# Output staging in a batched attention-weights × V kernel: head groups packed in pairs into wider slots, with matching product layout, back copies, store batches and semaphore counts

A Trainium2 kernel in Tile, reviewed for correctness before it was run.

## The reference

~~~python
import numpy as np
def setup_inputs():
    batch, n_heads, seq, head_dim = 8, 12, 1024, 64
    return {
        "attn_weights": np.random.randn(batch, n_heads, seq, seq).astype(np.float32),
        "v": np.random.randn(batch, n_heads, seq, head_dim).astype(np.float32),
    }
def reference(attn_weights: np.ndarray, v: np.ndarray) -> np.ndarray:
    return np.einsum('bhqs,bhsd->bhqd', attn_weights, v).astype(np.float32)
import numpy as _np_drawn
_drawn = setup_inputs
def setup_inputs():
    _np_drawn.random.seed(5946337)
    return _drawn()
~~~

## The kernel before

This version passed the check below.

~~~python
from contextlib import ExitStack
import concourse.bass as bass
import concourse.tile as tile
from concourse import bass_utils, mybir
from concourse.bass import ds, ts
from concourse._compat import with_exitstack
@with_exitstack
def kernel_body(
    ctx: ExitStack,
    tc: tile.TileContext,
    attn_weights: bass.AP,
    v: bass.AP,
    out: bass.AP,
):
    nc = tc.nc
    fp32 = mybir.dt.float32
    bf16 = mybir.dt.bfloat16
    PE, DVE, ACT = (getattr(mybir.EngineType, x) for x in ("PE", "DVE", "Activation"))
    B, H, Q, S = attn_weights.shape
    D = v.shape[-1]
    NH = B * H
    P = 128
    VH = 4
    VP = P // VH
    G = Q // VP // 2
    GH = G // 2
    HP = P // 2
    KW = S // (2 * P)
    SB = S // P
    V8 = 2 * VH
    VB = S // (P // V8) // SB
    VR = 32
    NV = NH // VH
    NU = 2 * NV
    HELD_FROM = NV - 8
    BY_SYNC = NV - 4
    NO = 8 + 2
    V_SLOT = 4
    V_AT_ONCE = 4
    V_LOADS = {2: 2, **{q: V_AT_ONCE for q in range(V_AT_ONCE, NV, V_AT_ONCE)}}
    HALVED = NU - 2
    TOGETHER = 8
    BURSTS = {8: ((0, 8),), 16: ((8, 2), (10, 6))}
    ENDS = [2 * q + 2 for q in BURSTS] + [HALVED]
    WHOLE = [n - m for m, n in zip([0] + ENDS, ENDS)]
    def slot(q):
        return q % NO
    attn_q = attn_weights.rearrange("b (hq four) (p r) s -> (b hq) (four p) (r s)", four=VH, p=VP)
    out_q = out.rearrange("b (hq four) (p r) d -> (b hq) (four p) (r d)", four=VH, p=VP)
    out_h = out.rearrange("b h q d -> (b h) q d")
    def out_n(q, fours):
        return out_h[ds(q * VH, fours * VH)].rearrange(
            "(n four) (p r) d -> (four p) n (r d)", four=VH, p=VP
        )
    v_h = v.rearrange("b h q d -> (b h) q d")
    def v_n(q, fours):
        return v_h[ds(q * VH, fours * VH)].rearrange(
            "(n eight) (p r) d -> (eight p) n (r d)", eight=V8, p=P // V8
        )
    def on_dve(g):
        return g % 8 in (0, 2, 4, 5, 7)
    def count_of(g):
        return sum(on_dve(x) == on_dve(g) for x in range(g + 1))
    PER_DVE = sum(on_dve(g) for g in range(G))
    PER_ACT = G - PER_DVE
    sem = tc.alloc_semaphore
    sb = lambda name, shape, dt: nc.alloc_sbuf_tensor(name, shape, dt).ap()
    ident = sb("ident", [P, P], fp32)
    spread = sb("spread", [P, V8, P + VB - 1], bf16)
    abf = [sb(f"abf{i}", [P, G, S], bf16) for i in range(2)]
    at = sb("at", [P, G, KW, P, 2], bf16)
    vr = sb("vr", [P, V_AT_ONCE // 2, VB, SB * D], bf16)
    vbf = sb("vbf", [P, SB, VH, D], bf16)
    ot = sb("ot", [P, GH, P], fp32)
    osb = sb("osb", [P, NO, 2 * G, D], fp32)
    v32 = osb[:, V_SLOT].rearrange("p r d -> p (r d)")
    v_first = v_n(0, 2)[:, 0].rearrange("p (half x) -> p half x", half=2)
    vr_first = vr[:, 0].rearrange("p (half b) x -> p half (b x)", half=2)
    bank = [nc.alloc_psum_tensor(f"bank{i}", [P, 512], fp32).ap() for i in range(8)]
    pt = [b.rearrange("p (k j) -> p k j", k=KW) for b in bank[:4]]
    po = bank[4:6]
    px = bank[6:8]
    s_abf = [sem(f"s_abf{i}") for i in range(2)]
    s_second = {n: sem(f"s_second{n}") for n in range(HALVED, NU)}
    s_v0, s_v, s_cast = sem("s_v0"), sem("s_v"), sem("s_cast")
    s_osb = sem("s_osb")
    s_held, s_end = sem("s_held"), sem("s_end")
    s_t = {True: sem("s_t_dve"), False: sem("s_t_act")}
    s_sp, s_m = sem("s_sp"), sem("s_m")
    s_back = sem("s_back")
    s_cp = [sem(f"s_cp{g}") for g in range(G - 4)]
    s_last, s_ot, s_vbf = sem("s_last"), sem("s_ot"), sem("s_vbf")
    s_out, s_fin = sem("s_out"), sem("s_fin")
    s_const, s_vr = sem("s_const"), sem("s_vr")
    s_half, s_free = sem("s_half"), sem("s_free")
    nc.sync.dma_start(out=v32, in_=v_first[:, 0])
    with tc.tile_critical(sync_engine=mybir.EngineType.Pool, no_gpsimd_drain=True):
        pe = nc.tensor
        def transpose_g(a, g, n):
            if g >= 4:
                pe.wait_ge(s_cp[g - 4], n)
            words = a[:, g].bitcast(fp32).rearrange("p (c k) -> p k c", k=KW)
            for k in range(KW):
                last = pe.matmul(
                    out=pt[g % 4][:, k],
                    lhsT=words[:, k],
                    rhs=ident,
                    is_transpose=True,
                    start=(k == 0),
                    stop=(k == KW - 1),
                )
            last.then_inc(s_t[on_dve(g)])
        def spread_v(n, banks):
            for pair in ((0, 2), (1, 3)):
                for b in range(VB):
                    for h in pair:
                        j = n % 2 * VH + h
                        rows = ds(j * (P // V8) // VR * VR, VR)
                        last = pe.matmul(
                            out=banks[h],
                            lhsT=spread[rows, j, ds(VB - 1 - b, P)],
                            rhs=vr[rows, n // 2, b],
                            start=(b == 0),
                            stop=(b == VB - 1),
                        )
                        if b == VB - 1:
                            last.then_inc(s_sp)
        def transpose_back(parts=((0, 4, px[0]), (4, 4, px[1]))):
            for j0, jn, ps in parts:
                for j in range(jn):
                    last = pe.matmul(
                        out=ps[:, ds(j * P, P)],
                        lhsT=ot[:, j0 + j],
                        rhs=ident,
                        is_transpose=True,
                        start=(j == 0),
                        stop=(j == jn - 1),
                    )
                last.then_inc(s_back)
        def multiply(outs, h, half):
            n = 0
            for kw in range(KW):
                for par in range(2):
                    last = pe.matmul(
                        out=outs,
                        lhsT=vbf[:, 2 * kw + par, h],
                        rhs=at[:, ds(half * GH, GH), kw, ds(h * VP, VP), par],
                        start=(n == 0),
                        stop=(n == SB - 1),
                    )
                    n += 1
            return last
        def pe_unit(i, n, both, loaded, it):
            pe.wait_ge(*loaded)
            for g in range(G):
                if g == GH:
                    pe.wait_ge(s_half, n)
                transpose_g(abf[i], g, n)
            pe.wait_ge(s_ot, both)
            if i == 0:
                pe.wait_ge(s_vr, it)
                which = pe.snap((it - 1) % V_AT_ONCE)
                with pe.If(which > 1):
                    with pe.If(which > 2):
                        spread_v(3, po + px)
                    with pe.Else():
                        spread_v(2, po + px)
                with pe.Else():
                    with pe.If(which > 0):
                        spread_v(1, po + px)
                    with pe.Else():
                        spread_v(0, po + px)
                pe.wait_ge(s_vbf, it * 4)
            transpose_back()
            pe.wait_ge(s_last, both)
            for hp in range(2):
                for h in range(2):
                    for half in range(2):
                        outs = po[hp][ds(half * D, D), ds(h * GH * VP, GH * VP)]
                        last = multiply(outs, 2 * hp + h, half)
                last.then_inc(s_m)
        pe.wait_ge(s_const, 4)
        with nc.Fori(1, NV + 1, 1, engines=(PE,)) as it:
            loaded = pe.snap(it * 16)
            second = pe.snap(it * 2)
            first = pe.snap(second - 1)
            both = pe.snap(it * 4)
            pe_unit(0, first, pe.snap(both - 2), (s_abf[0], loaded), it)
            pe_unit(1, second, both, (s_abf[1], loaded), it)
        pe.wait_ge(s_ot, 2 * (NU + 1))
        transpose_back()
        def engine(dve):
            eng = nc.vector if dve else nc.scalar
            copy = nc.vector.tensor_copy if dve else nc.scalar.copy
            per = PER_DVE if dve else PER_ACT
            e = 0 if dve else 1
            def spread_copy(h, ps, count):
                eng.wait_ge(s_sp, count)
                copy(
                    out=vbf[:, :, h], in_=ps.rearrange("p (k d) -> p k d", k=SB)
                ).then_inc(s_vbf)
            def back_copy(rows, j0, jn, ps, count):
                eng.wait_ge(s_back, count)
                return copy(
                    out=rows.rearrange("p (half j) d -> p j half d", half=2)[:, ds(j0, jn)],
                    in_=ps[:, ds(0, jn * P)].rearrange("p (j half d) -> p j half d", half=2, d=D),
                )
            def rows_of(n):
                return osb[:, slot(n // 2), ds(n % 2 * G, G)]
            def back_copies(rows, count, free=None):
                if free is not None:
                    eng.wait_ge(s_free, free)
                for k in range(2):
                    last = back_copy(rows, 4 * k, 4, px[k], count + k + 1)
                last.then_inc(s_out)
            def copy_g(g, count):
                eng.wait_ge(s_t[dve], count)
                ins = copy(
                    out=at[:, g].rearrange("c k j two -> c (k j two)"),
                    in_=bank[g % 4].bitcast(bf16),
                )
                if g < G - 4:
                    ins.then_inc(s_cp[g])
                elif g == (G - 1 if dve else G - 2):
                    ins.then_inc(s_last)
            def product(count):
                eng.wait_ge(s_m, count)
                copy(
                    out=ot.rearrange("c j (h p) -> c h j p", h=VH)[:, ds(2 * e, 2)],
                    in_=po[e].rearrange("c (h j p) -> c h j p", h=2, j=GH),
                ).then_inc(s_ot)
            mine = [g for g in range(G) if on_dve(g) == dve]
            def unit(n, base, rows, free):
                of_t, of_sp, of_back, of_m = base
                for g in mine:
                    copy_g(g, of_t + (n * per + count_of(g)))
                if n % 2 == 0:
                    spread_copy(e, po[e], of_sp + (2 * n + 2 * e + 2))
                    spread_copy(2 + e, px[e], of_sp + (2 * n + 2 * e + 2))
                if not dve:
                    back_copies(rows, of_back + 2 * n, free)
                product(of_m + (2 * n + e + 1))
            un = 4
            with nc.Fori(1, NU // un + 1, 1, engines=(DVE if dve else ACT,)) as it:
                base = [eng.snap(it * (un * k) - un * k) for k in (per, 2, 2, 2)]
                if dve:
                    for n in range(un):
                        unit(n, base, None, None)
                else:
                    first = eng.snap((it * 2 - 2) % NO)
                    second = eng.snap((it * 2 - 1) % NO)
                    before = eng.snap((it * 2 + (NO - 3)) % NO)
                    free = eng.snap(it + 0)
                    for n, q in enumerate((before, first, first, second)):
                        rows = osb[:, ds(q, 1), ds((n - 1) % 2 * G, G)].rearrange(
                            "p one r d -> p (one r) d"
                        )
                        unit(n, base, rows, free if n == 1 else None)
            k = 1 - e
            back_copy(rows_of(NU - 1), 4 * k, 4, px[k], 2 * NU + k + 1).then_inc(s_fin)
        nc.vector.memset(ident, 0.0).then_inc(s_const)
        nc.vector.memset(spread, 0.0).then_inc(s_const)
        for h in range(2):
            nc.vector.memset(ot[:, :, ds(h * HP, HP)], 0.0).then_inc(s_ot)
        for half in range(2):
            part = ds(half * (SB * D * VB // 4), SB * D * VB // 4)
            last = nc.vector.tensor_copy(out=vr_first[:, 0, part], in_=v32[:, part])
        last.then_inc(s_cast)
        engine(True)
        engine(False)
        nc.scalar.wait_ge(s_held, 16 * (BY_SYNC - HELD_FROM) // 2)
        pool = nc.gpsimd
        def load_attn(n):
            pieces = [(0, G)] if n < HALVED else [(0, GH), (GH, GH)]
            for g0, gn in pieces:
                pool.dma_start(
                    out=abf[n % 2][:, ds(g0, gn)].rearrange("p g s -> p (g s)"),
                    in_=attn_q[n // 2][:, ds((n % 2 * G + g0) * S, gn * S)],
                ).then_inc(s_abf[n % 2] if g0 == 0 else s_second[n], 16)
        def load_v(q, fours):
            pool.dma_start(
                out=vr[:, ds(q % V_AT_ONCE // 2, fours // 2)].rearrange("p n b x -> p n (b x)"),
                in_=v_n(q, fours),
            ).then_inc(s_v, 16)
        def store(q, fours, eng, done):
            eng.wait_ge(s_out, 2 * (q + fours) + 1)
            at_slot = osb[:, ds(slot(q), fours)].rearrange("p n r d -> p n (r d)")
            eng.dma_start(
                out=out_n(q, fours), in_=at_slot,
                **({"single_packet": True} if eng is pool and fours == 2 else {}),
            ).then_inc(done, 16)
        def store_2(q):
            store(q, 2, pool, s_held)
        load_attn(0)
        pool.dma_start(out=vr_first[:, 1], in_=v_first[:, 1]).then_inc(s_v0, 16)
        load_attn(1)
        tc.wait_critical_data_deps()
        pool.wait_ge(s_const, 2)
        pool.affine_select(
            out=ident,
            in_=ident,
            compare_op=mybir.AluOpType.not_equal,
            fill=1.0,
            base=0,
            pattern=[[-1, P]],
            channel_multiplier=1,
        ).then_inc(s_const)
        pool.wait_ge(s_const, 3)
        pool.affine_select(
            out=spread,
            in_=spread,
            compare_op=mybir.AluOpType.not_equal,
            fill=1.0,
            base=VB - 1,
            pattern=[[-P, V8], [-1, P + VB - 1]],
            channel_multiplier=VB,
        ).then_inc(s_const)
        for n in range(NU - 2):
            q, i = n // 2, n % 2
            if i == 0 and q + 1 in V_LOADS:
                pool.wait_ge(s_sp, 4 * (q + 1))
                load_v(q + 1, V_LOADS[q + 1])
            pool.wait_ge(s_t[True], (n + 1) * PER_DVE)
            load_attn(n + 2)
            if i == 0 and q % TOGETHER == 0 and 0 < q <= HELD_FROM:
                for q0, fours in BURSTS[q]:
                    store(q0, fours, pool, s_osb)
        for q in range(HELD_FROM, BY_SYNC, 2):
            store_2(q)
        pool.drain()
        nc.sync.sem_inc(s_free, NO // 2)
        nc.sync.sem_inc(s_half, WHOLE[0])
        nc.sync.wait_ge(s_cast, 1)
        nc.sync.wait_ge(s_v0, 16)
        nc.sync.sem_inc(s_vr, 2)
        for k in range(1, NV // 2):
            stored = 2 * (k - 1)
            if stored in BURSTS:
                done = list(BURSTS).index(stored)
                nc.sync.wait_ge(s_osb, 16 * sum(len(BURSTS[x]) for x in BURSTS if x <= stored))
                nc.sync.sem_inc(s_free, TOGETHER // 2)
                nc.sync.sem_inc(s_half, WHOLE[done + 1])
            if 2 * k in V_LOADS:
                nc.sync.wait_ge(s_v, 16 * (1 + list(V_LOADS).index(2 * k)))
                nc.sync.sem_inc(s_vr, V_LOADS[2 * k])
        for n in range(HALVED, NU):
            nc.sync.wait_ge(s_second[n], 16)
            nc.sync.sem_inc(s_half)
        nc.sync.wait_ge(s_osb, 16 * sum(len(x) for x in BURSTS.values()))
        store(NV - 4, 2, nc.sync, s_end)
        store(NV - 2, 1, nc.sync, s_end)
        nc.sync.wait_ge(s_fin, 2)
        nc.sync.wait_ge(s_out, NU)
        nc.sync.dma_start(
            out=out_q[NV - 1], in_=osb[:, slot(NV - 1)].rearrange("p r d -> p (r d)")
        ).then_inc(s_end, 16)
        landed = nc.scalar.alloc_register("landed")
        nc.scalar.reg_mov(landed, 16 * 3)
    tc.keep_in_program_order(nc.scalar.wait_ge(s_end, nc.scalar.snap(landed)))
    tc.keep_in_program_order(nc.scalar.sem_inc(s_end, 1))
_INS = ['attn_weights', 'v']
_OUTS = [((8, 12, 1024, 64), 'float32')]
def kernel(**inputs):
    import numpy as _np
    import concourse.bacc as _bacc
    import concourse.tile as _tile
    from concourse import mybir as _mybir
    from concourse.bass_utils import run_bass_kernel_spmd as _run
    nc = _bacc.Bacc("TRN2", target_bir_lowering=False, num_devices=1)
    arrays, args = {}, []
    for name in _INS:
        a = _np.ascontiguousarray(inputs[name])
        if a.dtype.kind in "iu":
            a = a.astype(_np.int64)
        arrays[f"in_{name}_dram"] = a
        args.append(nc.dram_tensor(f"in_{name}_dram", a.shape, _mybir.dt.from_np(a.dtype), kind="ExternalInput").ap())
    for i, (shape, dtype) in enumerate(_OUTS):
        dt = _mybir.dt.from_np(_np.dtype(dtype))
        args.append(nc.dram_tensor(f"out_{i}_dram", shape, dt, kind="ExternalOutput").ap())
    with _tile.TileContext(nc) as tc:
        kernel_body(tc, *args)
    r = _run(nc, [arrays], core_ids=[0])
    got = tuple(r.results[0][f"out_{i}_dram"] for i in range(len(_OUTS)))
    return got[0]
~~~

## The change

The change lengthens the contiguous run that each partition writes to DRAM. Two groups of four heads now share one of five staging slots. Each partition holds 64 consecutive output rows of one of eight heads, so one store moves 16 KiB per partition instead of two runs of 8 KiB. To get there, the product copy splits the row index into `p` and `pp` while filling `ot`, and the copy back from PSUM moves each 64-partition half to its place. Store batches, slot indices and completion counts are redrawn for the paired slots, and the last two groups leave in one store.

~~~diff
--- before.py
+++ after.py
@@ -31,27 +31,25 @@
     VB = S // (P // V8) // SB
     VR = 32
     NV = NH // VH
     NU = 2 * NV
-    HELD_FROM = NV - 8
+    HELD_FROM = NV - 10
     BY_SYNC = NV - 4
     NO = 8 + 2
     V_SLOT = 4
     V_AT_ONCE = 4
     V_LOADS = {2: 2, **{q: V_AT_ONCE for q in range(V_AT_ONCE, NV, V_AT_ONCE)}}
     HALVED = NU - 2
-    TOGETHER = 8
-    BURSTS = {8: ((0, 8),), 16: ((8, 2), (10, 6))}
+    BURSTS = {8: ((0, 8),), 16: ((8, 2), (10, 4))}
     ENDS = [2 * q + 2 for q in BURSTS] + [HALVED]
     WHOLE = [n - m for m, n in zip([0] + ENDS, ENDS)]
     def slot(q):
-        return q % NO
+        return q % NO // 2
     attn_q = attn_weights.rearrange("b (hq four) (p r) s -> (b hq) (four p) (r s)", four=VH, p=VP)
-    out_q = out.rearrange("b (hq four) (p r) d -> (b hq) (four p) (r d)", four=VH, p=VP)
     out_h = out.rearrange("b h q d -> (b h) q d")
     def out_n(q, fours):
         return out_h[ds(q * VH, fours * VH)].rearrange(
-            "(n four) (p r) d -> (four p) n (r d)", four=VH, p=VP
+            "(n eight) (p r) d -> (eight p) n (r d)", eight=V8, p=P // V8
         )
     v_h = v.rearrange("b h q d -> (b h) q d")
     def v_n(q, fours):
         return v_h[ds(q * VH, fours * VH)].rearrange(
@@ -71,10 +69,10 @@
     at = sb("at", [P, G, KW, P, 2], bf16)
     vr = sb("vr", [P, V_AT_ONCE // 2, VB, SB * D], bf16)
     vbf = sb("vbf", [P, SB, VH, D], bf16)
     ot = sb("ot", [P, GH, P], fp32)
-    osb = sb("osb", [P, NO, 2 * G, D], fp32)
-    v32 = osb[:, V_SLOT].rearrange("p r d -> p (r d)")
+    osb = sb("osb", [P, NO // 2, 4 * G, D], fp32)
+    v32 = osb[:, V_SLOT // 2, ds(0, 2 * G)].rearrange("p r d -> p (r d)")
     v_first = v_n(0, 2)[:, 0].rearrange("p (half x) -> p half x", half=2)
     vr_first = vr[:, 0].rearrange("p (half b) x -> p half (b x)", half=2)
     bank = [nc.alloc_psum_tensor(f"bank{i}", [P, 512], fp32).ap() for i in range(8)]
     pt = [b.rearrange("p (k j) -> p k j", k=KW) for b in bank[:4]]
@@ -124,18 +122,18 @@
                             stop=(b == VB - 1),
                         )
                         if b == VB - 1:
                             last.then_inc(s_sp)
-        def transpose_back(parts=((0, 4, px[0]), (4, 4, px[1]))):
-            for j0, jn, ps in parts:
-                for j in range(jn):
+        def transpose_back():
+            for j0 in range(0, GH, 4):
+                for j in range(4):
                     last = pe.matmul(
-                        out=ps[:, ds(j * P, P)],
+                        out=px[j0 // 4][:, ds(j * P, P)],
                         lhsT=ot[:, j0 + j],
                         rhs=ident,
                         is_transpose=True,
                         start=(j == 0),
-                        stop=(j == jn - 1),
+                        stop=(j == 3),
                     )
                 last.then_inc(s_back)
         def multiply(outs, h, half):
             n = 0
@@ -198,21 +196,25 @@
                 eng.wait_ge(s_sp, count)
                 copy(
                     out=vbf[:, :, h], in_=ps.rearrange("p (k d) -> p k d", k=SB)
                 ).then_inc(s_vbf)
-            def back_copy(rows, j0, jn, ps, count):
+            def back_copy(rows, n, k, count):
                 eng.wait_ge(s_back, count)
-                return copy(
-                    out=rows.rearrange("p (half j) d -> p j half d", half=2)[:, ds(j0, jn)],
-                    in_=ps[:, ds(0, jn * P)].rearrange("p (j half d) -> p j half d", half=2, d=D),
-                )
-            def rows_of(n):
-                return osb[:, slot(n // 2), ds(n % 2 * G, G)]
-            def back_copies(rows, count, free=None):
+                for pp in range(2):
+                    last = copy(
+                        out=rows[ds(n // 2 % 2 * HP, HP), ds(pp * 2 * G + n % 2 * G, G)].rearrange(
+                            "p (half j) d -> p j half d", half=2
+                        )[:, ds(4 * k, 4)],
+                        in_=px[k][ds(pp * HP, HP)].rearrange(
+                            "p (j half d) -> p j half d", half=2, d=D
+                        ),
+                    )
+                return last
+            def back_copies(rows, n, count, free=None):
                 if free is not None:
                     eng.wait_ge(s_free, free)
                 for k in range(2):
-                    last = back_copy(rows, 4 * k, 4, px[k], count + k + 1)
+                    last = back_copy(rows, n, k, count + k + 1)
                 last.then_inc(s_out)
             def copy_g(g, count):
                 eng.wait_ge(s_t[dve], count)
                 ins = copy(
@@ -225,10 +227,10 @@
                     ins.then_inc(s_last)
             def product(count):
                 eng.wait_ge(s_m, count)
                 copy(
-                    out=ot.rearrange("c j (h p) -> c h j p", h=VH)[:, ds(2 * e, 2)],
-                    in_=po[e].rearrange("c (h j p) -> c h j p", h=2, j=GH),
+                    out=ot.rearrange("c j (pp h p) -> c h j pp p", pp=2, h=VH)[:, ds(2 * e, 2)],
+                    in_=po[e].rearrange("c (h j p pp) -> c h j pp p", h=2, j=GH, pp=2),
                 ).then_inc(s_ot)
             mine = [g for g in range(G) if on_dve(g) == dve]
             def unit(n, base, rows, free):
                 of_t, of_sp, of_back, of_m = base
@@ -237,28 +239,25 @@
                 if n % 2 == 0:
                     spread_copy(e, po[e], of_sp + (2 * n + 2 * e + 2))
                     spread_copy(2 + e, px[e], of_sp + (2 * n + 2 * e + 2))
                 if not dve:
-                    back_copies(rows, of_back + 2 * n, free)
+                    back_copies(rows, (n - 1) % un, of_back + 2 * n, free)
                 product(of_m + (2 * n + e + 1))
             un = 4
             with nc.Fori(1, NU // un + 1, 1, engines=(DVE if dve else ACT,)) as it:
                 base = [eng.snap(it * (un * k) - un * k) for k in (per, 2, 2, 2)]
                 if dve:
                     for n in range(un):
                         unit(n, base, None, None)
                 else:
-                    first = eng.snap((it * 2 - 2) % NO)
-                    second = eng.snap((it * 2 - 1) % NO)
-                    before = eng.snap((it * 2 + (NO - 3)) % NO)
+                    now = eng.snap((it - 1) % (NO // 2))
+                    before = eng.snap((it + (NO // 2 - 2)) % (NO // 2))
                     free = eng.snap(it + 0)
-                    for n, q in enumerate((before, first, first, second)):
-                        rows = osb[:, ds(q, 1), ds((n - 1) % 2 * G, G)].rearrange(
-                            "p one r d -> p (one r) d"
-                        )
+                    for n, q in enumerate((before, now, now, now)):
+                        rows = osb[:, ds(q, 1)].rearrange("p one r d -> p (one r) d")
                         unit(n, base, rows, free if n == 1 else None)
             k = 1 - e
-            back_copy(rows_of(NU - 1), 4 * k, 4, px[k], 2 * NU + k + 1).then_inc(s_fin)
+            back_copy(osb[:, slot(NV - 1)], NU - 1, k, 2 * NU + k + 1).then_inc(s_fin)
         nc.vector.memset(ident, 0.0).then_inc(s_const)
         nc.vector.memset(spread, 0.0).then_inc(s_const)
         for h in range(2):
             nc.vector.memset(ot[:, :, ds(h * HP, HP)], 0.0).then_inc(s_ot)
@@ -281,11 +280,11 @@
             pool.dma_start(
                 out=vr[:, ds(q % V_AT_ONCE // 2, fours // 2)].rearrange("p n b x -> p n (b x)"),
                 in_=v_n(q, fours),
             ).then_inc(s_v, 16)
-        def store(q, fours, eng, done):
-            eng.wait_ge(s_out, 2 * (q + fours) + 1)
-            at_slot = osb[:, ds(slot(q), fours)].rearrange("p n r d -> p n (r d)")
+        def store(q, fours, eng, done, ready=None):
+            eng.wait_ge(s_out, ready or 2 * (q + fours) + 1)
+            at_slot = osb[:, ds(slot(q), fours // 2)].rearrange("p n r d -> p n (r d)")
             eng.dma_start(
                 out=out_n(q, fours), in_=at_slot,
                 **({"single_packet": True} if eng is pool and fours == 2 else {}),
             ).then_inc(done, 16)
@@ -321,9 +320,9 @@
                 pool.wait_ge(s_sp, 4 * (q + 1))
                 load_v(q + 1, V_LOADS[q + 1])
             pool.wait_ge(s_t[True], (n + 1) * PER_DVE)
             load_attn(n + 2)
-            if i == 0 and q % TOGETHER == 0 and 0 < q <= HELD_FROM:
+            if i == 0 and q in BURSTS:
                 for q0, fours in BURSTS[q]:
                     store(q0, fours, pool, s_osb)
         for q in range(HELD_FROM, BY_SYNC, 2):
             store_2(q)
@@ -337,9 +336,9 @@
             stored = 2 * (k - 1)
             if stored in BURSTS:
                 done = list(BURSTS).index(stored)
                 nc.sync.wait_ge(s_osb, 16 * sum(len(BURSTS[x]) for x in BURSTS if x <= stored))
-                nc.sync.sem_inc(s_free, TOGETHER // 2)
+                nc.sync.sem_inc(s_free, sum(fours for _, fours in BURSTS[stored]) // 2)
                 nc.sync.sem_inc(s_half, WHOLE[done + 1])
             if 2 * k in V_LOADS:
                 nc.sync.wait_ge(s_v, 16 * (1 + list(V_LOADS).index(2 * k)))
                 nc.sync.sem_inc(s_vr, V_LOADS[2 * k])
@@ -347,16 +346,12 @@
             nc.sync.wait_ge(s_second[n], 16)
             nc.sync.sem_inc(s_half)
         nc.sync.wait_ge(s_osb, 16 * sum(len(x) for x in BURSTS.values()))
         store(NV - 4, 2, nc.sync, s_end)
-        store(NV - 2, 1, nc.sync, s_end)
         nc.sync.wait_ge(s_fin, 2)
-        nc.sync.wait_ge(s_out, NU)
-        nc.sync.dma_start(
-            out=out_q[NV - 1], in_=osb[:, slot(NV - 1)].rearrange("p r d -> p (r d)")
-        ).then_inc(s_end, 16)
+        store(NV - 2, 2, nc.sync, s_end, NU)
         landed = nc.scalar.alloc_register("landed")
-        nc.scalar.reg_mov(landed, 16 * 3)
+        nc.scalar.reg_mov(landed, 16 * 2)
     tc.keep_in_program_order(nc.scalar.wait_ge(s_end, nc.scalar.snap(landed)))
     tc.keep_in_program_order(nc.scalar.sem_inc(s_end, 1))
 _INS = ['attn_weights', 'v']
 _OUTS = [((8, 12, 1024, 64), 'float32')]
~~~

## The check

The check is the build for the chip, then a run in the instruction-level simulator with its race detector on. The run must end, and the outputs must be finite and agree with the reference within bounds. The ways it can end:

A. it passes
B. a data race: two accesses to the same memory (SBUF, PSUM or DRAM) that nothing orders, a PSUM bank conflict among them
C. a semaphore race: a wait that different increments can meet, or an increment or clear that is not ordered with a wait and can change what the wait sees
D. deadlock or hang: instructions wait on each other for ever, whether the build finds the cycle, the simulator stops, or the run times out
E. NaN or inf turns up in an output or on the way
F. wrong values: finite, but they differ from the reference by more than the check allows
G. a read of memory that was never written or still holds another tile's data, or an access out of bounds
H. the build refuses the kernel: no space, an operand or instruction that the hardware rules do not allow, or a check of the builder such as low-precision accumulation
I. the chip stops the program with an error

## The review, before the run

Constants: NV=24, NU=48, G=16, GH=8, five slots of 64×64 fp32. `osb` keeps its 80 KiB per partition.

**Layout.** An output row is 32p+16i+8·half+j, with p=2p'+pp. `po[e]` holds (h j p) along the free axis, so `"c (h j p pp) -> c h j pp p"` splits it correctly. `ot` becomes [half·64+d, j, pp·64+h·16+p']. The transpose puts pp·64+h·16+p' on the partitions of `px[k]`. `back_copy` reads `px[k][ds(pp * HP, HP)]` and writes partitions (q%2)·64+h·16+p' at row pp·32+16i+8·half+j. `out_n` expects partition eight·16+p' and row 64p'+r', with eight=4(q%2)+h. These agree. Every store begins at an even q. The two values of q%2, pp, i, k and half cover each slot fully, so no unwritten bytes are stored.

**Slots.** `slot(q)` is (q%10)//2, the pair index mod 5. ACT uses `now`=(it-1)%5 and `before`=(it+3)%5=(it-2)%5. The arguments (n-1)%4 = 3,0,1,2 give the right parity and half. On trip 1, `before` is slot 4, which receives zeros that pair 4 overwrites later on the same engine. `v32` lies in slot 2. It is first overwritten on trip 3, after the cast, `s_cast`, `s_vr` and the PE chain.

**Slot reuse.** ACT waits `s_free >= it` before its first write to `now`.
- The initial 5 admit pairs 0–4.
- Burst 8 stores q 0–7 (slots 0–3) and adds 4, admitting pairs 5–8 on those slots.
- Burst 16 stores q 8–9 (slot 4) and q 10–13 (slots 0, 1) and adds 3, admitting pairs 9, 10 and 11.

The total is 12 for 12 trips. The held stores of q 14, 16 and 18 use slots 2, 3 and 4. Sync stores q 20 and 22 from slots 0 and 1. None of these is overwritten afterwards.

**Store readiness.** Unit N's back copies carry result N-1 and raise `s_out` to N+1, so `2 * (q + fours) + 1` is right: 17, 21, 29, 33, 37, 41, 45. The last store passes `ready`=48, covering results through 46. `s_fin >= 2` covers result 47, whose disjoint j halves come from ACT and DVE. Only the last copy of each group increments, and its engine is in order, as before.

**Completion counts.**
- `s_held` gets three DMAs, and the wait is 16·6//2=48.
- `s_osb` gets three, and the waits are 16 and 48. Burst 16 cannot start until units beyond 18 run, which `s_half` withholds until sync has passed the first wait.
- `s_end` gets two, and `landed` is 32.

**Progress.** WHOLE stays 18, 16, 12. Pool reaches burst 16 at n=32 and needs `s_out` only to 29. Unit 34 is the first to need that burst landed. No cycle forms.

**PSUM.** PE rewrites `px` only after `s_ot`, which ACT raises in `product` after its back copies. While ACT reads `px[0]`, PE can write only other banks: `px[1]`, the `po` banks or, in the next unit, the `pt` banks. DVE and ACT write disjoint h ranges of `ot`. All of `ot` is memset beforehand.

**Operands.** The 64-partition copies start at 0 or 64 on both sides, with three free dimensions. A register-held slot offset now combines with a start partition of 64. The partition part is static, so this should lower normally.

The least trusted place is `product`: `"c j (pp h p) -> c h j pp p"` yields four free dimensions on each side. The Trainium skill's SBUF page describes a 4-D operand layout. The pattern also collapses: (j pp) merges in the destination at stride 64, and (h j) merges in the source at stride 32, leaving three each. A builder that counted dimensions strictly before merging, with a limit of three on ACT, would refuse it.

**Numerics.** The values and the accumulation order are untouched. Only positions move, through fp32 transposes and copies.

Chances: A 76%, B 4%, C 3%, D 3%, E 1%, F 4%, G 1%, H 7%, I 1%.

Forecast: A

## The result

The version passed the check. It also gave the right result on a Trainium2 chip.

## An earlier try

An earlier version of this change deadlocked:

~~~text
DeadlockException: Deadlock detected!
simulate(): machine quiescent with 7 timeline(s) still parked — deadlock:
  core 0 I-1051: parked on SemWait { wait: SyncWait { sync_type: semaphore, id: 107, ant_name: Some("s_osb"), wait_mode: sem_ge_imm, wait_value: Some(48), wait_reg: None }, receive_overhead_ns: 0 }
  core 0 I-108: parked on SemWait { wait: SyncWait { sync_type: semaphore, id: 134, ant_name: Some("s_half"), wait_mode: sem_ge_reg, wait_value: None, wait_reg: Some("PE_tmp_85") }, receive_overhead_ns: 12 }
  core 0 I-667: parked on SemWait { wait: SyncWait { sync_type: semaphore, id: 110, ant_name: Some("s_t_dve"), wait_mode: sem_ge_reg, wait_value: None, wait_reg: Some("DVE_tmp_664") }, receive_overhead_ns: 7 }
  core 0 I-669: parked on DeviceAcquire { device: Engine { engine: DVE, component: WAIT_STAGE }, role: OTHER, parts: DeviceParts { mask: 65535, mode: 0 } }
  core 0 I-842: parked on SemWait { wait: SyncWait { sync_type: semaphore, id: 111, ant_name: Some("s_t_act"), wait_mode: sem_ge_reg, wait_value: None, wait_reg: Some("Activation_tmp_839") }, receive_overhead_ns: 8 }
[cut]
~~~

From that version to this one:

~~~diff
--- before.py
+++ after.py
@@ -39,7 +39,6 @@
     V_AT_ONCE = 4
     V_LOADS = {2: 2, **{q: V_AT_ONCE for q in range(V_AT_ONCE, NV, V_AT_ONCE)}}
     HALVED = NU - 2
-    TOGETHER = 8
     BURSTS = {8: ((0, 8),), 16: ((8, 2), (10, 4))}
     ENDS = [2 * q + 2 for q in BURSTS] + [HALVED]
     WHOLE = [n - m for m, n in zip([0] + ENDS, ENDS)]
@@ -322,7 +321,7 @@
                 load_v(q + 1, V_LOADS[q + 1])
             pool.wait_ge(s_t[True], (n + 1) * PER_DVE)
             load_attn(n + 2)
-            if i == 0 and q % TOGETHER == 0 and 0 < q <= HELD_FROM:
+            if i == 0 and q in BURSTS:
                 for q0, fours in BURSTS[q]:
                     store(q0, fours, pool, s_osb)
         for q in range(HELD_FROM, BY_SYNC, 2):
~~~

## Why

**The gate that issues the second burst.** This place decided between a hang and a pass, and the earlier try shows it. That try kept `if i == 0 and q % TOGETHER == 0 and 0 < q <= HELD_FROM:` while `HELD_FROM` had gone from `NV - 8` (16) to `NV - 10` (14). For q=16 the test `16 <= 14` is false, so Pool never issued `BURSTS[16]`.

Only the one store of burst 8 could then raise `s_osb`, to 16. In Pool's order the held stores follow the loop, and they raise `s_held`, not `s_osb`. In sync's order, k=9 gives `stored` = 16 and a wait for 16·3 = 48, ahead of its `sem_inc(s_half, ...)`. This matches the printed park on `s_osb` with `wait_value: Some(48)`. A second wait for 48 stands after the loops, but sync meets the one at k=9 first.

`s_half` had received 18 + 16 = 34. PE's `pe.wait_ge(s_half, n)` needs 35 at zero-based unit 34, so PE parked. DVE and ACT parked on `s_t`, which PE raises later. The root is a wait with no producer left, and the other engines queue behind it. The log is cut, so not all seven timelines are seen. Pool's own park, at its wait on `s_t[True]`, is read from the code.

The fix is `if i == 0 and q in BURSTS:`. The table that sync counts from now also decides what Pool issues.

**Counts on `s_osb`.** The three stores share one semaphore. The wait for 16 cannot be met by burst 16: Pool reaches that burst only after unit 32 is transposed, and `s_half` stays at 18 until sync has passed the wait for 16. The wait for 48 asks for all three stores.

**Slot reuse.** ACT waits `s_free` before its first write to `now`. The increments are 5, then 4, then 3, and there are 12 trips. Burst 16 covers pairs 4, 5 and 6, whose slots 4, 0 and 1 the last three trips reuse. Keeping `(10, 6)` beside the new `HELD_FROM` would have stored groups 14 and 15 twice (not run).

**The last store.** The default wait for q=22 is 2·24+1 = 49, but `s_out` ends at 48, one per ACT unit. `store(NV - 2, 2, nc.sync, s_end, NU)` asks for 48, and `s_fin` covers the last result. Without the `ready` argument sync would wait for ever (not run). `landed` at 16·2 matches the two stores on `s_end`.

**Layout.** `"c (h j p pp) -> c h j pp p"` splits the row index on the source side, and `"c j (pp h p) -> c h j pp p"` places pp in the upper bit of the `ot` column, so the transpose brings each pp to one 64-partition half of `px`. `back_copy` then moves that half to partitions `ds(n // 2 % 2 * HP, HP)`. This is the order of the DRAM view that `out_n` gives with `eight=V8`. Swapping p and pp in the source pattern alone would give finite but misplaced rows (not run). The correct results in the simulator and on the chip support the mapping.

**Not settled.** The build took the copies with four written free dimensions, but nothing shows whether it merged them first. No timing is shown, so the gain from 16 KiB runs is unproven.

## On a chip

A simulator pass leaves open the real landing times of DMAs: the Trainium skill's DMA page says that two DMAs in flight on one semaphore can meet a count before the first has fully landed, and here the code keeps burst 16 out of flight until the wait for 16 on `s_osb` has passed. The stated Trainium2 run gave the right result, which supports this without covering every timing.

## The review in hindsight

The forecast was right. The deciding step was the count over bursts, units and trips: "Pool reaches burst 16 at n=32 and needs `s_out` only to 29. Unit 34 is the first to need that burst landed." The earlier try stalls exactly where that chain loses its burst.

There is one real gap. The review took it as given that Pool issues burst 16 and never quoted `if i == 0 and q in BURSTS:`. It did not evaluate that condition at q=8 and q=16, although that one line separates this version from the deadlock.

It placed least trust in the dimension count of `product`, with 7% on H. The build accepted that copy, so the caution was not borne out. The more fragile place was the agreement between Pool's gate and sync's waits.

## What to carry to other kernels

When a threshold constant moves, evaluate every condition that uses it at each loop index that must still fire. In the earlier try one stale comparison removed a burst, and a semaphore awaited at 48 could get no further than 16. Let the producer's gate and the consumer's count come from the same table. When a deadlock parks several engines, look first for the wait whose increments are never issued, since the others may only be queued behind it.
